# A change to a kernel

A Trainium2 kernel in raw Bass. Each change is traced through the code before it is run; then its result is given, and at the end why.

## The inputs

From the reference program:

~~~python
D_MODEL = 1024
BATCH = 1
SEQ = 512
DEPTH = 2
DEC_BATCH = 8
DEC_SEQ = 1
PAST_LEN = 256
PAGE_SIZE = 128
N_A = DEPTH // 2
N_B = DEPTH - N_A
HEAD_DIM = 64
N_HEADS = D_MODEL // (2 * HEAD_DIM)
QK_DIM = N_HEADS * 2 * HEAD_DIM
V_DIM = N_HEADS * 2 * HEAD_DIM
D_FF = ((8 * D_MODEL // 3 + 255) // 256) * 256
CONV_WIDTH = 31
ROPE_THETA = 10000.0
Q_BLOCK = 128
EPS = 1e-6
LAMBDA_STD = 0.1
kernel_name = "yoco_conformer_diffattn_step"
_drawn_inputs = setup_inputs
def setup_inputs(seed: int = 0) -> dict:
    key = jax.random.key(seed)
    ks = jax.random.split(key, 32)
    n_pages = PAST_LEN // PAGE_SIZE
    n_pool = (DEC_BATCH * n_pages * 5) // 4
    f32 = jnp.float32
    nrm = lambda k, shape, s: jax.random.normal(k, shape, f32) * s
    gain = lambda k, shape: 1.0 + 0.02 * jax.random.normal(k, shape, f32)
    page_table = jax.random.permutation(ks[5], n_pool)[:DEC_BATCH * n_pages]
    page_table = page_table.reshape(DEC_BATCH, n_pages).astype(jnp.int32)
    return {
        "x_prompt": nrm(ks[0], (BATCH, SEQ, D_MODEL), 1.0),
        "x_sample": nrm(ks[1], (DEC_BATCH, DEC_SEQ, D_MODEL), 1.0),
        "state_conv": nrm(ks[2], (N_A, DEC_BATCH, CONV_WIDTH - 1, D_MODEL), 0.5),
        "cache_k": nrm(ks[3], (n_pool, PAGE_SIZE, N_HEADS, 2 * HEAD_DIM), 1.0),
        "cache_v": nrm(ks[4], (n_pool, PAGE_SIZE, N_HEADS, 2 * HEAD_DIM), 1.0),
        "page_table": page_table,
        "norm_ffn": gain(ks[6], (DEPTH, 2, D_MODEL)),
        "ffn_w_in": nrm(ks[7], (DEPTH, 2, D_MODEL, 2 * D_FF), D_MODEL ** -0.5),
        "ffn_w_out": nrm(ks[8], (DEPTH, 2, D_FF, D_MODEL), D_FF ** -0.5),
        "norm_mix": gain(ks[9], (DEPTH, D_MODEL)),
        "conv_w_in": nrm(ks[10], (N_A, D_MODEL, 2 * D_MODEL), D_MODEL ** -0.5),
        "conv_b_in": nrm(ks[11], (N_A, 2 * D_MODEL), 0.02),
        "conv_dw": nrm(ks[12], (N_A, CONV_WIDTH, D_MODEL), CONV_WIDTH ** -0.5),
        "conv_dw_b": nrm(ks[13], (N_A, D_MODEL), 0.02),
        "conv_ln_g": gain(ks[14], (N_A, D_MODEL)),
        "conv_ln_b": nrm(ks[15], (N_A, D_MODEL), 0.02),
        "conv_w_out": nrm(ks[16], (N_A, D_MODEL, D_MODEL), D_MODEL ** -0.5),
        "conv_b_out": nrm(ks[17], (N_A, D_MODEL), 0.02),
        "kv_norm": gain(ks[18], (D_MODEL,)),
        "w_kv": nrm(ks[19], (D_MODEL, QK_DIM + V_DIM), D_MODEL ** -0.5),
        "w_q": nrm(ks[20], (N_B, D_MODEL, QK_DIM), D_MODEL ** -0.5),
        "lambda_q1": nrm(ks[21], (N_B, HEAD_DIM), LAMBDA_STD),
        "lambda_k1": nrm(ks[22], (N_B, HEAD_DIM), LAMBDA_STD),
        "lambda_q2": nrm(ks[23], (N_B, HEAD_DIM), LAMBDA_STD),
        "lambda_k2": nrm(ks[24], (N_B, HEAD_DIM), LAMBDA_STD),
        "subln_g": gain(ks[25], (N_B, 2 * HEAD_DIM)),
        "w_o": nrm(ks[26], (N_B, V_DIM, D_MODEL), V_DIM ** -0.5),
        "norm_final": gain(ks[27], (D_MODEL,)),
    }
def setup_inputs(seed=0):
    import zlib
    import numpy as np
    out = dict(_drawn_inputs(seed))
    spreads = {}
    factors = {'norm_ffn': 3.76,
     'norm_mix': 2.667,
     'conv_b_in': 2.754,
     'conv_ln_g': 3.259,
     'conv_ln_b': 2.867,
     'kv_norm': 2.906,
     'lambda_q1': 4.077,
     'lambda_k1': 6.874,
     'subln_g': 41.346,
     'norm_final': 9.702,
     'conv_b_out': 5.392}
    for name, (base, spread) in spreads.items():
        noise = np.random.default_rng([zlib.crc32(name.encode()), seed]).standard_normal(out[name].shape)
        drawn = base * np.exp(spread * noise) if base else spread * noise
        out[name] = __import__('jax').numpy.asarray(drawn.astype(out[name].dtype))
    for name, factor in factors.items():
        out[name] = (out[name] * factor).astype(out[name].dtype)
    return out
~~~

## The kernel

This version passes the check below. Parts that the changes do not touch are left out, as marked.

~~~python
import math
from contextlib import ExitStack
import numpy as np
import concourse.bass as bass
from concourse import mybir
from concourse.alu_op_type import AluOpType as ALU
F32 = mybir.dt.float32
F32R = mybir.dt.float32r
BF16 = mybir.dt.bfloat16
I32 = mybir.dt.int32
ACT = mybir.ActivationFunctionType
AX = mybir.AxisListType
P = 128
D = 1024
KD = D // P
SEQ = 512
NS = 8
T = SEQ + NS
HALF = T // 2
FF = 2816
KF = FF // P
HEADS = 8
HD = 64
CW = 31
PAST = 256
PAGE = 128
NPG = PAST // PAGE
NPOOL = NS * NPG * 5 // 4
EPS = 1e-6
SCALE = HD ** -0.5
LAM_INIT = 0.8 - 0.6 * math.exp(-0.3 * 1)
KW = KF // 2
MIX = KF - KD
NEG = -1.0e30
VEC = {}
# ... lines 36 to 40 left out
NVEC = _at
C_ID, C_ROT, C_MASK, C_PAIR, C_EVEN, C_ODD = 0, P, 2 * P, 3 * P, 3 * P + HD, 3 * P + HD + 1
NCST = C_ODD + 1
DVE_TAPS, PE_TAPS, ACT_TAPS = 18, 6, 7
# ... lines 45 to 50 stand in the diff
        self.groups = chunks // 4
        self.chunk0 = self.unit0 = self.pair0 = self.h0 = self.set = self.next = None
def plan(w_in, w_out, c_in, c_out, w_kv, w_q, w_o):
    def pair(w, half):
        v = w.rearrange("(k p) (a m c) -> a p m k c", p=P, a=2, c=P)
        return lambda g, c: v[(c % 2) ^ half, :, 2 * g + c // 2, :, :]
# ... lines 57 to 68 left out
    chunk = unit = pairs = h = sets = 0
# ... lines 70 to 83 left out
def trunk(nc, xT, vec_d, cst_d, rope_d, lam_d, stateT, state, cache_k, cache_v, pages, w_in, w_out, c_in, c_out,
          w_kv, w_q, w_o, y_d, conv_d, new_state_d, k_d, v_d, vs_d):
    q_dram = nc.dram_tensor("q_dram", (HEADS, NS * P), F32, kind="Internal").ap()
    phases = plan(w_in, w_out, c_in, c_out, w_kv, w_q, w_o)
    KIND = {}
# ... lines 89 to 91 left out
    with ExitStack() as ctx:
        def sb(name, shape, dt=F32):
            return ctx.enter_context(nc.sbuf_tensor(name, shape, dt))
        def sem(name):
            return ctx.enter_context(nc.semaphore(name))
        cursor = [-(-nc.sbuf_base // 32) * 32]
        top = cursor[0]
        def place(name, shape, dt=F32, at=None):
            size = int(np.prod(shape[1:])) * (2 if dt == BF16 else 4)
            if at is None:
                at = cursor[0]
# ... lines 103 to 121 left out
        cst = place("cst", [P, NCST])
# ... lines 123 to 144 left out
        junk, = (place("junk", [P, P], at=where["vec"][0] + VEC["dw"] * 4),)
        XG, HH, HL = where["xg_hi"][0], where["h_hi"][0], where["h_lo"][0]
        room = MIX * T * 4
        def over(base, size, items):
            made, at = [], base
            for name, shape in items:
                made.append(place(name, shape, at=at))
                at = where[name][1]
            assert at <= base + size, (items, at - base - size)
            return made
        lam_row, lam_prod = over(HH, room, [("lam_row", [1, 4, HD]), ("lam_prod", [1, 2, HD])])
        conv, made_0 = over(HL, room, [("conv", [P, KD, T]), ("made_0", [P, ACT_TAPS - 1, SEQ])])
        glu, conv_b, tail, diag, made_1 = over(HH, room, [
            ("glu", [P, 2, CW - 1 + T]), ("conv_b", [P, SEQ]), ("tail", [P, KD, CW - 1 + NS]), ("diag", [P, 2, PE_TAPS, P]),
            ("made_1", [P, ACT_TAPS, SEQ])])
        STATE_TILES = 4
        past, = over(HH + (KF - STATE_TILES) * T * 4, STATE_TILES * T * 4, [("past", [P, KD, CW - 1, NS])])
# ... lines 162 to 168 stand in the diff
        cs_q, kprod = over(HL + KF * T * 4 - late, late, [("cs_q", [P, 2, T]), ("kprod", [P, NPG * BATCH, P])])
# ... lines 170 to 179 stand in the diff
        ps_rot = ps_all[:, 6:8, 0:HALF]
        q_bank = ps_all[:, 5:6, 0:HALF].broadcast_to([P, 2, HALF])
        def halves(ap):
            return ap.rearrange("p (a b) -> p a b", a=2)
# ... lines 184 to 226 left out
        dve_self = sem("dve_self")
        in_kt, in_vt = sem("in_kt"), sem("in_vt")
        vec_in = sem("vec_in")
        x_in = [sem(f"x_in{i}") for i in range(4)]
# ... lines 231 to 236 stand in the diff
        scores_done = sem("scores_done")
        max_done = sem("max_done")
        exp_done = sem("exp_done")
        a_done = sem("a_done")
        aT_done = sem("aT_done")
        aT_copied = sem("aT_copied")
        o_done = sem("o_done")
        o_taken, o_var, o_inv, o_normed, o_turned = sem("o_taken"), sem("o_var"), sem("o_inv"), sem("o_normed"), sem("o_turned")
        o_hi_made = sem("o_hi_made")
        o_lo_made = sem("o_lo_made")
        kprod_done = sem("kprod_done")
        kred_done = sem("kred_done")
        d_new, d_scores, d_max, d_exp, d_weights = (sem(n) for n in ("d_new", "d_scores", "d_max", "d_exp", "d_weights"))
        d_turned, d_turned_read, d_out, d_squared, d_stat, d_normed = (
            sem(n) for n in ("d_turned", "d_turned_read", "d_out", "d_squared", "d_stat", "d_normed"))
# ... lines 252 to 269 left out
        def groups(engine, ph, body, first=False, last=False):
# ... lines 271 to 292 left out
        def col(name, i):
            at = VEC[name] + i
            return vec[:, at:at + 1] if isinstance(at, int) else vec[:, bass.ds(at, 1)]
        def at(tensor, m):
# ... lines 297 to 305 left out
        EARLY = 5
        LN_DIRECT = 5
        ln_sq = [t_out[:, 0, :], t_out[:, 1, :], t_act[:, 1, :]]
        Q0 = KIND["q"][0].unit0
# ... lines 310 to 318 stand in the diff
        def diagonal(m, i):
            return diag[:, (m + i // PE_TAPS) % 2 if isinstance(m, int) else m, i % PE_TAPS, :]
        products = [[made_0[:, i, :] for i in range(ACT_TAPS - 1)] + [sq[:, 0, 0:SEQ]],
                    [made_1[:, i, :] for i in range(ACT_TAPS)]]
# ... lines 323 to 325 left out
        def _(sp):
            def load_chunk(ph, g, c):
                n = ph.chunk0 + 4 * g + c
                if not (isinstance(n, int) and n < 4):
                    wait_then_address(sp, weights_ready, n - 3)
                dst = raw[:, c, 0:ph.tiles * P].rearrange("p (k c) -> p k c", c=P)
                sp.dma_start(dst, ph.weights(g, c)).then_inc(raw_full[c], 16)
            def load_k(i, page_ids):
                h, j = divmod(i, 2)
                if i >= 2:
                    sp.wait_ge(kprod_done, i - 1)
                for g in range(NPG):
                    for b in range(BATCH):
                        pg = page_ids[NPG * (BATCH * j + b) + g]
# ... lines 340 to 348 stand in the diff
                sp.dma_start(qb[:, :, :].rearrange("p b f -> p (b f)"), q_dram[h:h + 1, :].broadcast_to([P, NS * P])
                             ).then_inc(qb_full, 16)
            def load_v(n, i, page_ids):
                if n:
                    sp.wait_ge(v_page_used, i // NPG + 1)
                strip = cache_v[bass.ds(page_ids[i], 1), :, n * SEQ:(n + 1) * SEQ].rearrange("a t f -> (a t) f")
                sp.dma_start(v_pages[:, i, :], strip).then_inc(v_page_full[i], 16)
            def queries(ph):
# ... lines 357 to 361 left out
                sp.wait_ge(chunk_used, ph.chunk0)
                page_ids = [sp.value_load(pages_s[0:1, i:i + 1], min_val=0, max_val=NPOOL - 1) for i in range(NS * NPG)]
# ... lines 364 to 367 left out
                for h in range(HEADS):
                    pass_q(h)
                    if h == 6:
                        sp.wait_ge(chunk_used, ph.chunk0 + ph.chunks)
# ... lines 372 to 385 left out
            sp.dma_start(vec[:, :], vec_d).then_inc(vec_in, 16)
            for i in range(len(x_in)):
                k = slice(i * KD // len(x_in), (i + 1) * KD // len(x_in))
                if i < 2:
                    half = slice(i * KD // 2, (i + 1) * KD // 2)
                    dst = raw[:, 0, i * KD // 2 * P:(i + 1) * KD // 2 * P].rearrange("p (k c) -> p k c", c=P)
                    sp.dma_start(dst, first_chunk.weights(0, 0)[:, half, :]).then_inc(raw_full[0] if i else first_half, 16)
                sp.dma_start(x[:, k, :], xT[:, k, :]).then_inc(x_in[i], 16)
            load_chunk(first_chunk, 0, 1)
            sp.dma_start(cst[:, :], cst_d).then_inc(inputs, 16)
            sp.dma_start(lam_row[0:1, :, :], lam_d).then_inc(inputs, 16)
            sp.dma_start(pages_s[0:1, :], pages).then_inc(inputs, 16)
            load_chunk(first_chunk, 0, 2)
            load_chunk(first_chunk, 0, 3)
            sp.dma_start(past[:, :, :, :], stateT).then_inc(in_state, 16)
# ... lines 401 to 412 left out
            sp.wait_ge(kv_out, N_KV_OUT)
            sp.wait_ge(out_done, N_OUT)
        @block.tensor
        def _(pe):
            def chunk(ph, g, c, between=(), tiles=None, halves=(0, 1), to=None):
                n = ph.chunk0 + 4 * g + c
                u = ph.unit0 + (4 * g + c if ph.per == 1 else 2 * g + c // 2)
                part = c % ph.per
                slot = c % 2 if ph.per == 1 else c // 2
                tiles = tiles or range(ph.tiles)
                very_first = isinstance(n, int) and n == 0
                if very_first:
                    pe.wait_ge(first_lo, 1)
                else:
                    pe.wait_ge(weights_ready, n + 1)
                if part == 0 and not (isinstance(u, int) and u < 2):
                    pe.wait_ge(drained, u - 1)
                opening = isinstance(g, int) and g == 0 and (c < ph.per or ph.kind == "conv_out" and c == 1) and ph.kind != "v"
                last_v = ph.kind == "v" and g == ph.groups - 1 and c == 3
                for k in tiles:
                    if very_first and k == KD // 2:
                        pe.wait_ge(weights_ready, 1)
                    if k in between:
                        between[k]()
                    kk = part * ph.tiles + k
                    if ph.kind == "down":
                        hi, lo, need = h_hi[:, kk], h_lo[:, kk], (h_ready, ph.h0 - KF + kk + 1)
                    elif ph.kind == "conv_out":
                        hi, lo, need = h_hi[:, MIX + kk], h_lo[:, MIX + kk], (h_ready, ph.h0 - KD + kk + 1)
                    elif ph.kind == "o":
                        hi, lo, need = h_hi[:, MIX + kk], h_lo[:, MIX + kk], (o_lo_made, HEADS + halves[-1])
                    else:
                        hi, lo, need = xg_hi[:, kk], xg_lo[:, kk], (xg_ready, KD * ph.set + kk + 1)
                    if opening:
                        pe.wait_ge(*need)
                    for i, (w, m) in enumerate(((w_hi, hi), (w_hi, lo), (w_lo, hi))):
                        for s in halves:
                            mm = nc.tensor.matmul(to[:, s, :] if to else unit[slot][:, s, :], w[:, c % 2, k * P:(k + 1) * P],
                                                  m[:, s * HALF:(s + 1) * HALF], start=kk == 0 and i == 0,
                                                  stop=kk == ph.per * ph.tiles - 1 and i == 2)
                    if last_v and k < KD - 1:
                        mm.then_inc(xg_free, 1)
                if tiles[-1] == ph.tiles - 1:
                    if halves[-1] == 1:
                        mm.then_inc(chunk_used, 1)
                    elif ph.kind == "q":
                        mm.then_inc(half_done, 1)
            def mean(m, src, out):
                for s in range(2):
                    mm = nc.tensor.matmul(out[:, s, :], ones_d[:, :], src[:, s * HALF:(s + 1) * HALF],
                                          start=m == 0, stop=m == KD - 1)
                return mm
            def tap_products(m):
# ... lines 466 to 469 left out
                for i in range(n):
                    if i % PE_TAPS == 0:
                        pe.wait_ge(diag_made, PE_TAPS * m + min(i + PE_TAPS, n))
                    mm = nc.tensor.matmul(ps_all[:, 4 + m % 2, :], diagonal(m, i), glu[:, m % 2, v + i:v + i + SEQ],
                                          start=i == 0, stop=i == n - 1)
                mm.then_inc(pe_tapped, 1)
# ... lines 476 to 480 left out
            def layer_norm(made):
                tap_products(KD - 1)
                for m in range(KD - 3, KD):
                    mm = conv_mean(m)
                mm.then_inc(mean_done, 1)
# ... lines 486 to 491 left out
            def variance(sums, free):
# ... lines 493 to 497 left out
                for s in range(2):
                    mm = nc.tensor.matmul(ps_stat[:, s, :], ones_d[:, :], acc[:, s * HALF:(s + 1) * HALF], start=True, stop=True)
                mm.then_inc(var_done, 1)
# ... lines 501 to 506 left out
            def turn_v(m):
# ... lines 508 to 512 left out
                for t in range(SEQ // P):
                    mm = nc.tensor.transpose(ps_all[:, 6, t * P:(t + 1) * P], t_gate[:, m % 2, t * P:(t + 1) * P],
                                             cst[:, C_ID:C_ID + P])
                mm.then_inc(v_turned, 1)
            def scores(s):
                h, t = divmod(s, SEQ // P)
                keys = (t + 1) * P
                if t == 0:
                    pe.wait_ge(rope_done, KD + h + 1)
                if s >= 2:
                    pe.wait_ge(exp_done, s - 1)
                else:
                    pe.wait_ge(drained, Q0 + s + 1)
                for c in range(2):
                    rows = slice(c * HD, (c + 1) * HD)
                    nc.tensor.matmul(ps_all[:, 2 * (s % 2) + c, 0:keys], q_slots[rows, h % Q_SLOTS, t * P:(t + 1) * P],
                                     kT[rows, h, 0:keys], start=True, stop=False)
                for c in range(2):
                    mm = nc.tensor.matmul(ps_all[:, 2 * (s % 2) + c, keys - P:keys], ident_b[:, :], mask_b[:, :],
                                          start=False, stop=True)
                mm.then_inc(scores_done, 1)
            def turn_a(s):
# ... lines 535 to 540 stand in the diff
                mm.then_inc(aT_done, 1)
            def values(s):
                h, t = divmod(s, SEQ // P)
                pe.wait_ge(aT_copied, s + 1)
                if s:
                    pe.wait_ge(o_taken, s)
                for k in range(t + 1):
                    mm = nc.tensor.matmul(ps_all[:, 6, t * P:(t + 1) * P], aT[s % 2][:, k, :],
                                          vT[:, k, h * P:(h + 1) * P], start=k == 0, stop=k == t)
                mm.then_inc(o_done, 1)
            def turn_o(h):
                pe.wait_ge(o_normed, h + 1)
                if h:
                    pe.wait_ge(o_lo_made, h)
# ... lines 555 to 560 stand in the diff
                if i == 0:
                    pe.wait_ge(drained, Q0 + m)
                if i == 2:
                    pe.wait_ge(half_drained, k + 1)
                half = KD // 2
                chunk(ph, m // 4, m % 4, tiles=range(i % 2 * half, (i % 2 + 1) * half), halves=(i // 2,), to=q_bank)
            def sample_scores(n):
                rows, mine = slice(n * HD, (n + 1) * HD), slice(n * BATCH, (n + 1) * BATCH)
                pe.wait_ge(d_new, 1 + 2 * (n + 1))
                pe.wait_ge(o_lo_made, (SCORES_AT[n] - 8) // 4 + 1)
                pe.wait_ge(kred_done, HEADS * (n + 1))
                for g in range(NPG):
                    nc.tensor.matmul(ps_all[rows, 7, g * P:(g + 1) * P], s_dec[:, g, mine].rearrange("p h j -> p (h j)"),
                                     cst[:, C_ID:C_ID + P], start=True, stop=True)
                nc.tensor.matmul(ps_all[rows, 7, PAST:PAST + 1], z_dec[:, mine].rearrange("p h b c -> p (h b c)"),
                                 ones_d[:, 0:1], start=True, stop=True).then_inc(d_scores, 1)
# ... lines 577 to 582 stand in the diff
                nc.tensor.matmul(ps_all[:, 7, 2 * HD:2 * HD + half], p_dec[rows, PAST:PAST + 1].broadcast_to([HD, P]),
                                 cst[rows, C_PAIR + n * half:C_PAIR + (n + 1) * half], start=True, stop=True).then_inc(d_turned, 1)
            def sample_values(n, b):
                pe.wait_ge(d_turned_read, n + 1)
                if n == 0 and b == 0:
# ... lines 588 to 598 stand in the diff
                chunk(q, 0, 0, {EARLY: lambda: variance(sums, (rstd_made, made))})
# ... lines 600 to 606 stand in the diff
                    if s < 4 * (KD - Q_FIRST):
# ... lines 608 to 613 stand in the diff
                            pe.wait_ge(drained, Q0 + Q_FIRST)
                        values(s - 1)
                    h, t = divmod(s - 7, 4)
                    if t == 0 and 0 <= h < HEADS:
# ... lines 618 to 623 stand in the diff
                    if s in TURN_AT:
                        turn_samples(TURN_AT.index(s))
# ... lines 626 to 632 stand in the diff
                o = KIND["o"][0]
                chunk(o, 0, 0, tiles=range(KD // 2), halves=(0,))
                pe.wait_ge(d_inv, 2)
                nc.tensor.matmul(ps_all[:, 4, 0:HD], inv[0:HD, 0:1].broadcast_to([HD, P]), cst[0:HD, C_ID:C_ID + HD],
                                 start=True, stop=True).then_inc(d_spread, 1)
                chunk(o, 0, 0, tiles=range(KD // 2, KD), halves=(0,))
                chunk(o, 0, 1, halves=(0,))
            sums = 0
            made = 0
            for ph in phases:
                if fresh(ph):
                    sums += KD
                def ramp():
                    half = KD // 2
                    chunk(ph, 0, 0, tiles=range(half))
                    for k in range(half):
                        chunk(ph, 0, 1, tiles=range(k, k + 1))
# ... lines 650 to 693 left out
        def _(act):
            def round_hi(ph, g, c):
# ... lines 696 to 700 left out
                nc.scalar.activation(w_hi[:, c % 2, 0:w], raw[:, c, 0:w], ACT.Copy).then_inc(hi_made, 1)
            def ahead(ph, g, c):
                to = coming(ph, g, c)
                if to:
                    round_hi(*to)
            def x_hi(s, m):
                nc.scalar.activation(xg_hi[:, m, :], x[:, m, :], ACT.Copy, scale=gain(s, m)).then_inc(xg_hi_made, 1)
# ... lines 708 to 718 left out
            half = KD // 2 * P
# ... lines 720 to 723 left out
            nc.scalar.activation(w_hi[:, 0, 0:half], raw[:, 0, 0:half], ACT.Copy).then_inc(first_hi, 1)
            for m in range(KD):
# ... lines 726 to 728 left out
                if m == 1:
                    act.wait_ge(raw_full[0], 16)
                    nc.scalar.activation(w_hi[:, 0, half:2 * half], raw[:, 0, half:2 * half], ACT.Copy).then_inc(hi_made, 1)
# ... lines 732 to 739 left out
            nc.scalar.activation(ident_b[:, :], cst[:, C_ID:C_ID + P], ACT.Copy).then_inc(mask_made, 1)
            nc.scalar.activation(mask_b[:, :], cst[:, C_MASK:C_MASK + P], ACT.Copy).then_inc(mask_made, 1)
# ... lines 742 to 744 left out
            def up(ph):
                def body(g):
                    for q in range(2):
# ... lines 748 to 759 left out
                        nc.scalar.activation(at(h_hi, 2 * g + q), t_out[:, q, :], ACT.Copy).then_inc(h_hi_made, 1)
                groups(act, ph, body, first=True, last=True)
            def residual(ph):
                key = (ph.kind, ph.j)
                sums = SUMS_BEFORE[key]
                def body(g):
                    for c in range(4):
# ... lines 767 to 770 left out
                        if c % ph.per == ph.per - 1:
# ... lines 772 to 774 left out
                            if final:
                                nc.scalar.activation(sq[:, slot, :], at(x, m), ACT.Square).then_inc(squared, 1)
# ... lines 777 to 781 left out
                            else:
                                nc.scalar.activation(sq[:, slot, :], at(x, m), ACT.Square).then_inc(squared, 1)
                groups(act, ph, body, last=True)
            def conv_in(ph):
# ... lines 786 to 823 left out
                for m in range(KD):
# ... lines 825 to 827 left out
                    to = sq[:, m % 2, :] if m < LN_DIRECT else ln_sq[m - LN_DIRECT]
                    nc.scalar.activation(to, conv[:, m, :], ACT.Square).then_inc(squared, 1)
                act.dma_start(conv_d, tail[:, :, :]).then_inc(out_done, 16)
                root()
                for m in range(KD):
# ... lines 833 to 836 left out
                    nc.scalar.activation(h_hi[:, MIX + m, :], t_act[:, m % 2, :], ACT.Copy).then_inc(h_hi_made, 1)
            def swap(r, u):
                act.wait_ge(drained, u + 1)
                for b in range(4):
                    to, of = b * (HD // 2), (b ^ 1) * (HD // 2)
                    act.dma_start(t_out[to:to + HD // 2, r % 2, :], t_gate[of:of + HD // 2, r % 2, :]).then_inc(swapped[r % 2], 16)
# ... lines 843 to 854 left out
            def store_v(m):
                act.wait_ge(v_turned, m + 1)
                nc.scalar.activation(v_tok[:, m, :], ps_all[:, 6, :], ACT.Copy).then_inc(v_copied, 1)
# ... lines 858 to 876 left out
            def attention():
                def exps(s):
# ... lines 879 to 882 left out
                    for c in range(2):
                        e = nc.scalar.activation(pr[:, s % 2, c, 0:keys], ps_all[:, 2 * (s % 2) + c, 0:keys], ACT.Exp,
                                                 bias=nmx[:, s % 2, c:c + 1],
                                                 accum_out=lsum[:, s // 4 % 2, s % 4, c:c + 1])
                    e.then_inc(exp_done, 1)
# ... lines 888 to 895 stand in the diff
                    if s + 1 < STEPS:
                        exps(s + 1)
# ... lines 898 to 905 stand in the diff
                        act.wait_ge(d_max, n + 1)
                        nc.scalar.activation(p_dec[rows, :], ps_all[rows, 7, 0:PAST + 1], ACT.Exp, bias=mx_s[rows, 1:2],
                                             accum_out=mx_s[rows, 2:3]).then_inc(d_exp, 1)
                    if 1 <= s <= STEPS:
                        h, t = divmod(s - 1, 4)
                        act.wait_ge(o_done, s)
                        o_t = ps_all[:, 6, t * P:(t + 1) * P]
                        nc.scalar.activation(junk[:, :], o_t, ACT.Square, accum_out=ssq[:, h % 2, t:t + 1])
                        nc.scalar.activation(o_raw[h % 2][:, t, :], o_t, ACT.Copy).then_inc(o_taken, 1)
# ... lines 915 to 918 left out
                    if t == 0 and 0 <= h < HEADS:
                        if h >= HEADS // 2:
                            act.wait_ge(kprod_done, 2 * HEADS - 1 if h == HEADS // 2 else 2 * HEADS)
# ... lines 922 to 924 left out
                act.wait_ge(d_out, 1)
                nc.scalar.activation(dec_sq[:, :], dec_o[:, :], ACT.Square).then_inc(d_squared, 1)
                act.wait_ge(d_normed, 1)
                nc.scalar.activation(h_hi[:, MIX:KF, SEQ:T], dec_n[:, :].rearrange("p (h b) -> p h b", h=HEADS),
                                     ACT.Copy, scale=sub_g[:, 0:1]).then_inc(o_hi_made, 1)
# ... lines 930 to 949 left out
        def _(dve):
# ... lines 951 to 962 left out
            def ahead(ph, g, c):
                to = coming(ph, g, c)
# ... lines 965 to 970 left out
            def rms():
# ... lines 972 to 979 left out
                nc.vector.scalar_tensor_tensor(rstd[:, :], acc[:, :], 1.5, rstd[:, :], ALU.add, ALU.mult).then_inc(rstd_made, 1)
# ... lines 981 to 984 left out
            def first_sum(m):
# ... lines 986 to 988 left out
                nc.vector.tensor_tensor(acc[:, :], acc[:, :], sq[:, m % 2, :], ALU.add).then_inc(summed, 2 if m == 1 else 1)
            half = KD // 2 * P
            dve.wait_ge(first_hi, 1)
            nc.vector.tensor_tensor(w_lo[:, 0, 0:half], raw[:, 0, 0:half], w_hi[:, 0, 0:half], ALU.subtract).then_inc(first_lo, 1)
# ... lines 993 to 1008 left out
            nc.vector.tensor_reduce(lam_s[0:1, 0:2], lam_prod[0:1, :, :], AX.X, ALU.add).then_inc(lam_step, 1)
# ... lines 1010 to 1019 left out
            def up(ph):
# ... lines 1021 to 1032 left out
                def past_taps(g):
# ... lines 1034 to 1036 left out
                    nc.vector.tensor_tensor(weighed[:, :, :], past[:, bass.ds(m, 1)].rearrange("p a j b -> p (a j) b"),
                                            w.unsqueeze(2).broadcast_to([P, CW - 1, NS]), ALU.mult).then_inc(weighed_done, 1)
                    dve.wait_ge(weighed_done, g)
                    to = state_sum[:, bass.ds(m, 1), :].rearrange("p a b -> p (a b)")
                    nc.vector.tensor_reduce(to, weighed[:, :, :].rearrange("p j b -> p b j"), AX.X, ALU.add).then_inc(state_added, 1)
                    dve.wait_ge(state_added, g)
                    nc.vector.tensor_scalar(to, to, col("dw_b", m), None, ALU.add).then_inc(state_ready, 1)
# ... lines 1044 to 1053 left out
            def residual(ph):
                s = SET_AFTER[ph.kind, ph.j]
                def body(g):
                    for c in range(4):
# ... lines 1058 to 1061 left out
                        if last:
                            op, by = {"down": (ALU.mult, 0.5), "o": (ALU.mult, 1.0)}.get(ph.kind) or (ALU.add, col("b_out", m))
                            xm = halves(at(x, m))
                            nc.vector.scalar_tensor_tensor(xm, unit[slot], by, xm, op, ALU.add).then_inc(drained, 1)
                        if c == 3 and isinstance(m, int) and m == KD - 1:
                            sums = SUMS_BEFORE[ph.kind, ph.j] + KD
                            if ph is not last_phase:
                                dve.wait_ge(squared, SQUARES_BEFORE[ph.kind, ph.j] + KD)
                                dve.wait_ge(summed, sums - 1)
                                nc.vector.tensor_tensor(acc[:, :], acc[:, :], sq[:, slot, :], ALU.add).then_inc(summed, 1)
# ... lines 1072 to 1097 left out
            def finish(m, q):
# ... lines 1099 to 1101 left out
                nc.vector.tensor_tensor(a, a, ps_all[:, 4 + q, :], ALU.add).then_inc(conv_done, 1)
            def conv_in(ph):
# ... lines 1104 to 1109 left out
                def body(g):
                    for q in range(2):
# ... lines 1112 to 1117 left out
                        nc.vector.scalar_tensor_tensor(glu[:, q, CW - 1:CW - 1 + T], t_out[:, q, :], col("b_in", m), t_act[:, q, :],
                                                       ALU.add, ALU.mult).then_inc(glu_done, 1)
# ... lines 1120 to 1131 left out
                        nc.vector.tensor_tensor(a, a, b, ALU.add).then_inc(joined, 1)
# ... lines 1133 to 1138 left out
                nc.vector.tensor_tensor(a, a, products[1][0], ALU.add).then_inc(joined, 1)
# ... lines 1140 to 1142 left out
                for m in range(KD):
                    cm = halves(conv[:, m, :])
                    nc.vector.tensor_tensor(cm, cm, ps_rot, ALU.subtract).then_inc(centred, 1)
                for i in range(1, KD - LN_DIRECT):
# ... lines 1147 to 1149 left out
                    nc.vector.tensor_tensor(acc[:, :], acc[:, :] if i > 1 else ln_sq[0], ln_sq[i], ALU.add).then_inc(ln_summed, 1)
# ... lines 1151 to 1197 left out
            def attention():
# ... lines 1199 to 1203 left out
                def combine(s):
# ... lines 1205 to 1211 left out
                    nc.vector.scalar_tensor_tensor(at_n[:, e, 0:keys], pr[:, e, 1, 0:keys], coef[:, e:e + 1], pr[:, e, 0, 0:keys],
                                                   ALU.mult, ALU.add).then_inc(a_done, 1)
# ... lines 1214 to 1220 left out
                def half_query(m, s):
                    q, cols = KIND["q"][0], slice(s * HALF, (s + 1) * HALF)
# ... lines 1223 to 1231 left out
                def own_scores(n):
                    mine = slice(n * BATCH, (n + 1) * BATCH)
                    dve.wait_ge(q_s_made, BATCH * (n + 1))
# ... lines 1235 to 1238 left out
                    for c in range(2):
                        rows = slice(c * HD, (c + 1) * HD)
                        nc.vector.scalar_tensor_tensor(z_dec[rows, mine, :, c], q_s[rows, mine, :], float(D),
                                                       kT[rows, mine, SEQ:T], ALU.mult, ALU.mult).then_inc(d_new, 1)
                def strip_scores(i):
                    h, j = divmod(i, 2)
                    dve.wait_ge(k_full[i % 2], 16 * NPG * BATCH * (h + 1))
# ... lines 1246 to 1249 left out
                    nc.vector.tensor_tensor(kprod[:, :, :].rearrange("p (g b) f -> p g b f", g=NPG), strips, q, ALU.mult
                                            ).then_inc(kprod_done, 1)
                    dve.wait_ge(kprod_done, i + 1)
                    nc.vector.tensor_reduce(s_dec[:, :, h, BATCH * 2 * j:BATCH * 2 * (j + 1)],
                                            kprod[:, :, :].rearrange("p (g b) (c d) -> p g (b c) d", g=NPG, c=2), AX.X, ALU.add
                                            ).then_inc(kred_done, 1)
                def sample_maxima(n):
                    rows = slice(n * HD, (n + 1) * HD)
                    dve.wait_ge(d_scores, n + 1)
                    nc.vector.tensor_reduce(mx_s[rows, 1:2], ps_all[rows, 7, 0:PAST + 1], AX.X, ALU.max, negate=True).then_inc(d_max, 1)
                def sample_weights(n):
                    rows = slice(n * HD, (n + 1) * HD)
                    dve.wait_ge(d_exp, n + 1)
                    link(nc.vector.reciprocal(mx_s[rows, 3:4], mx_s[rows, 2:3]))
                    link(nc.vector.tensor_tensor(mx_s[rows, 0:1], mx_s[rows, 3:4], pairco[rows, :], ALU.mult))
                    nc.vector.tensor_scalar(p_dec[rows, :], p_dec[rows, :], mx_s[rows, 0:1], None, ALU.mult).then_inc(d_weights, 1)
                def take_weights(n):
# ... lines 1267 to 1273 stand in the diff
                dve.wait_ge(in_rope[1], 16)
                whole_query(0)
                next_weights(0)
# ... lines 1277 to 1283 left out
                for s in range(STEPS + 6):
                    if s < STEPS:
                        combine(s)
                    if s + 2 < STEPS:
# ... lines 1288 to 1297 left out
                    if t == 0 and 0 <= h < HEADS:
                        l0 = lsum[:, h % 2, :, 0]
                        link(nc.vector.scalar_tensor_tensor(var[:, 0:SEQ // P], l0, EPS, l0, ALU.mult, ALU.mult))
                        dve.wait_ge(o_taken, SEQ // P * (h + 1))
                        nc.vector.scalar_tensor_tensor(var[:, 0:SEQ // P], ssq[:, h % 2, :], 1.0 / P, var[:, 0:SEQ // P],
                                                       ALU.mult, ALU.add).then_inc(o_var, 1)
                    h, t = divmod(s - 8, 4)
                    if t == 0 and 0 <= h < HEADS:
                        dve.wait_ge(o_hi_made, h + 1)
                        if h == HEADS // 2:
                            dve.wait_ge(rope_done, 2 * KD)
                        nc.vector.scalar_tensor_tensor(h_lo[:, MIX + h, 0:SEQ], ps_all[:, 7, :], sub_g[:, 0:1], h_hi[:, MIX + h, 0:SEQ],
                                                       ALU.mult, ALU.subtract).then_inc(o_lo_made, 1)
                    if s in (SCORES_AT[0] - 3, SCORES_AT[1] - 3):
                        own_scores(s > SCORES_AT[0])
                    if s - 1 in SCORES_AT:
                        sample_maxima(SCORES_AT.index(s - 1))
                    if s - 2 in SCORES_AT:
                        sample_weights(SCORES_AT.index(s - 2))
# ... lines 1317 to 1324 stand in the diff
                nc.vector.tensor_tensor(dec_n[:, :], ps_all[:, 4, 0:HD], dec_o[:, :], ALU.mult).then_inc(d_normed, 1)
                dve.wait_ge(o_hi_made, HEADS + 1)
                nc.vector.scalar_tensor_tensor(h_lo[:, MIX:KF, SEQ:T], dec_n[:, :].rearrange("p (h b) -> p h b", h=HEADS),
                                               sub_g[:, 0:1], h_hi[:, MIX:KF, SEQ:T], ALU.mult, ALU.subtract).then_inc(o_lo_made, 1)
            for ph in phases:
# ... lines 1330 to 1335 left out
                elif ph.kind == "conv_in":
                    conv_in(ph)
                elif ph.kind == "k":
                    rotary(ph)
                elif ph.kind == "q":
# ... lines 1341 to 1350 left out
        def _(pool):
# ... lines 1352 to 1380 left out
            def add_products():
                def into_conv(m):
                    pool.wait_ge(seven_added, 16 * (m + 1))
                    pool.wait_ge(conv_done, m + 1)
                    pool.dma_start(conv[:, m, 0:SEQ], products[m % 2][0], accum_op=ALU.add).then_inc(conv_added, 16)
                for m in range(KD):
                    p, pairs = products[m % 2], shares(m)[2] // 2
                    for i in range(pairs):
                        pool.wait_ge(products_made, ACT_TAPS * m + 2 * i + 2)
                        pool.dma_start(p[2 * i], p[2 * i + 1], accum_op=ALU.add).then_inc(pair_added[i], 16)
# ... lines 1391 to 1394 left out
                    pool.dma_start(p[0], p[2], accum_op=ALU.add).then_inc(four_added, 16)
# ... lines 1396 to 1399 left out
                    pool.dma_start(p[4], p[6], accum_op=ALU.add).then_inc(three_added, 16)
                    pool.wait_ge(four_added, 16 * (m + 1))
                    pool.wait_ge(three_added, 16 * (m + 1))
                    pool.dma_start(p[0], p[4], accum_op=ALU.add).then_inc(seven_added, 16)
            def load_for(ph):
# ... lines 1405 to 1408 left out
                elif ph.kind == "q":
                    pool.dma_start(cs_q[:, :, :], rope_d).then_inc(in_rope[1], 16)
                    pool.wait_ge(kv_out, N_KV_OUT)
                    pool.dma_start(kT[:, :, :], k_d).then_inc(in_kt, 16)
                    pool.dma_start(vT[:, :, :], v_d.rearrange("(t p) f -> p t f", p=P)).then_inc(in_vt, 16)
            def rotary(ph):
                def both(r):
                    pool.wait_ge(sin_done, r + 1)
                    pool.wait_ge(cos_done, r + 1)
                    nc.gpsimd.tensor_tensor(k_new[:, r, :], t_act[:, r % 2, :], t_out[:, r % 2, :], ALU.add).then_inc(rope_done, 1)
# ... lines 1419 to 1425 left out
            def attention():
                def rope(m):
                    r, slot = KD + m, m % Q_SLOTS
# ... lines 1429 to 1432 left out
                    if m >= Q_SLOTS:
                        pool.wait_ge(scores_done, SEQ // P * (m - Q_SLOTS + 1))
                    nc.gpsimd.tensor_tensor(q_s[:, m, :], t_act[:, r % 2, SEQ:T], t_out[:, r % 2, SEQ:T], ALU.add).then_inc(q_s_made, 1)
                    nc.gpsimd.tensor_tensor(q_slots[:, slot, 0:SEQ], t_act[:, r % 2, 0:SEQ], t_out[:, r % 2, 0:SEQ], ALU.add
# ... lines 1437 to 1439 left out
                    power(SEQ // P).then_inc(o_inv, 1)
                    pool.wait_ge(o_inv, h + 1)
                    nc.gpsimd.tensor_tensor(o_raw[h % 2], o_raw[h % 2], inv[:, 0:SEQ // P].unsqueeze(2).broadcast_to([P, SEQ // P, P]),
                                            ALU.mult).then_inc(o_normed, 1)
# ... lines 1444 to 1449 stand in the diff
                    head_power(h)
                pool.wait_ge(d_inv, 1)
                power(1, HD).then_inc(d_inv, 1)
            def power(n, rows=P):
                return nc.gpsimd.tensor_tensor(inv[0:rows, 0:n], var[0:rows, 0:n], minus_half[0:rows, 0:n], ALU.pow)
            for ph in phases:
# ... lines 1456 to 1458 left out
                elif ph.kind == "conv_in":
                    add_products()
                    squares[0] += KD
                elif ph.kind == "k":
                    rotary(ph)
                elif ph.kind == "q":
                    attention()
                elif ph.kind == "v":
                    for m in range(KD):
                        pool.wait_ge(drained, V0 + m + 1)
                        nc.gpsimd.tensor_copy(v_s[:, m, :], t_gate[:, m % 2, SEQ:T]).then_inc(vs_copied, 1)
                else:
                    add_squares()
def kernel(**inputs):
# ... lines 1473 to 1483 left out
    cst = np.concatenate([np.eye(P, dtype=f32), rot, np.where(i[None, :] > i[:, None], NEG, 0.0).astype(f32),
# ... lines 1485 to 1520 left out
~~~

## The check

Each version is built for the chip and then run in the instruction-level simulator with its race detector on. The run must end, and the outputs must be finite and agree with the reference within bounds. A version can fail by a data race, a semaphore race, a deadlock, NaN or inf, wrong values, a read of memory that it has not written, or a refusal by the build. The simulator fills memory that was never written with NaN and refuses most reads of bytes that still belong to an earlier tile.

## Change 1, to the kernel above

~~~diff
--- before.py
+++ after.py
@@ -45,6 +45,7 @@
 LAST_TAPS = (16, 11, 4)
 BATCH = NS // 2
 Q_FIRST, Q_SLOTS = 3, 3
+AT_STEP = BATCH * NS + 1
 class Phase:
     def __init__(self, kind, tiles, chunks, per, weights, j=0):
         self.kind, self.tiles, self.chunks, self.per, self.weights, self.j = kind, tiles, chunks, per, weights, j
@@ -162,7 +163,8 @@
         weighed, = over(where["sq"][0], 2 * T * 4, [("weighed", [P, CW - 1, NS])])
         k_new, = over(HL, room, [("k_new", [P, KD, T])])
         cs_k, v_tok = over(HH, room, [("cs_k", [P, 2, T]), ("v_tok", [P, KD, SEQ])])
-        kT, q_slots, at_n = over(HH, room, [("kT", [P, KD, T]), ("q_slots", [P, Q_SLOTS, T]), ("at_n", [P, 2, SEQ])])
+        kT, q_slots, at_n, q_t = over(HH, room, [("kT", [P, KD, T]), ("q_slots", [P, Q_SLOTS, T]), ("at_n", [P, 2, SEQ]),
+                                             ("q_t", [P, 2, P])])
         vT, pr, qb = over(HL, room, [("vT", [P, SEQ // P, D]), ("pr", [P, 2, 2, SEQ]), ("qb", [P, NS, P])])
         late = (KF - MIX) // 2 * T * 4
         k_strips, = over(HH + KF * T * 4 - late, late, [("k_strips", [P, 2, NPG * BATCH, P])])
@@ -170,10 +172,11 @@
         v_pages, = over(XG, 2 * KD * T * 4, [("v_pages", [P, NS * NPG, SEQ])])
         w_all, = over(where["w_hi"][0], 4 * KW * P * 4, [("w_all", [P, 4, KW * P])])
         aT = [w_all[:, :, KD * P + e * P:KD * P + (e + 1) * P] for e in range(2)]
+        av = pr[:, 0, 0, :]
         own, dec_o, dec_sq, dec_n, z_dec, s_dec, p_dec, at_dec, q_s = over(where["acc"][0], 3 * T * 4, [
             (n, [P, HD]) for n in ("own", "dec_o", "dec_sq", "dec_n")] + [
             ("z_dec", [P, HEADS, NS, 2]), ("s_dec", [P, NPG, HEADS, NS * 2]), ("p_dec", [P, PAST + 1]),
-            ("at_dec", [P, NPG, HD]), ("q_s", [P, HEADS, NS])])
+            ("at_dec", [P, NPG, NS * AT_STEP]), ("q_s", [P, HEADS, NS])])
         ps_all = ctx.enter_context(nc.psum_tensor("ps_all", [P, 8, 512], F32))
         unit = [ps_all[:, 2 * s:2 * s + 2, 0:HALF] for s in range(2)]
         ps_stat = ps_all[:, 4:6, 0:HALF]
@@ -231,6 +234,8 @@
         k_full = [sem(f"k_full{s}") for s in range(2)]
         v_page_full = [sem(f"v_page_full{i}") for i in range(NS * NPG)]
         q_stored, qb_full = sem("q_stored"), sem("qb_full")
+        q_turned, q_copied = sem("q_turned"), sem("q_copied")
+        d_cleared, d_av_copied, d_av_turned = sem("d_cleared"), sem("d_av_copied"), sem("d_av_turned")
         half_done, half_drained = sem("half_done"), sem("half_drained")
         q_s_made = sem("q_s_made")
         v_page_used = sem("v_page_used")
@@ -310,9 +315,11 @@
         K0 = KIND["k"][0].unit0
         V0 = KIND["v"][0].unit0
         STEPS = HEADS * (SEQ // P)
-        SCORES_AT = (12, 28)
-        TURN_AT = (14, 30)
-        V_AT = {23: (0, 0), 24: (0, 2), 25: (0, 4), 26: (0, 6), 32: (1, 0), 33: (1, 2), 34: (1, 4), 35: (1, 6)}
+        SCORES_AT = (12, 26)
+        TURN_AT = (14, 29)
+        V_AT = {22: (0, 0), 23: (0, 1), 24: (0, 2), 25: (0, 3), 26: (0, 4), 27: (0, 5), 28: (0, 6), 29: (0, 7),
+                31: (1, 0), 32: (1, 2), 33: (1, 4), 34: (1, 6)}
+        QUERY_TURN = {1: 1, 2: 2, 6: 3, 10: 4, 14: 5, 18: 6, 22: 7}
         K_AT = {s: i for i, s in enumerate((1, 2, 3, 4, 5, 6, 8, 10, 12, 14, 16, 18, 20, 22, 24, 25))}
         def shares(m):
             return LAST_TAPS if isinstance(m, int) and m == KD - 1 else (DVE_TAPS, PE_TAPS, ACT_TAPS)
@@ -340,9 +347,8 @@
                         strip = cache_k[bass.ds(pg, 1), :, h * P:(h + 1) * P].rearrange("a t f -> (a t) f")
                         sp.dma_start(k_strips[:, i % 2, BATCH * g + b, :], strip).then_inc(k_full[i % 2], 16)
             def pass_q(h):
-                sp.wait_ge(q_s_made, h + 1)
-                sp.dma_start(q_dram[h].rearrange("(b f) -> f b", b=NS), q_s[:, h, :],
-                             allow_slow_non_contiguous=True).then_inc(q_stored, 16)
+                sp.wait_ge(q_copied, h + 1)
+                sp.dma_start(q_dram[h].rearrange("(b f) -> b f", b=NS), q_t[0:NS, h % 2, :]).then_inc(q_stored, 16)
                 sp.wait_ge(q_stored, 16 * (h + 1))
                 if h:
                     sp.wait_ge(kprod_done, 2 * h)
@@ -535,6 +541,10 @@
                 pe.wait_ge(a_done, s + 1)
                 if s:
                     pe.wait_ge(aT_copied, s)
+                if s - 1 in QUERY_TURN:
+                    pe.wait_ge(q_copied, QUERY_TURN[s - 1] + 1)
+                if s == 0:
+                    pe.wait_ge(q_copied, 1)
                 for k in range(s % (SEQ // P) + 1):
                     mm = nc.tensor.transpose(ps_all[:, 4, k * P:(k + 1) * P],
                                              at_n[:, s % 2, k * P:(k + 1) * P], cst[:, C_ID:C_ID + P])
@@ -555,6 +565,9 @@
                 for t in range(SEQ // P):
                     mm = nc.tensor.transpose(ps_all[:, 7, t * P:(t + 1) * P], o_raw[h % 2][:, t, :], cst[:, C_ID:C_ID + P])
                 mm.then_inc(o_turned, 1)
+            def turn_q(m):
+                pe.wait_ge(q_s_made, m + 1)
+                nc.tensor.transpose(ps_all[0:NS, 4, 3 * P:4 * P], q_s[:, m, :], cst[:, C_ID:C_ID + P]).then_inc(q_turned, 1)
             def piece(s):
                 ph, (k, i) = KIND["q"][0], divmod(s, 4)
                 m = Q_FIRST + k
@@ -577,6 +590,7 @@
             def turn_samples(n):
                 rows, half = slice(n * HD, (n + 1) * HD), HD // 2
                 pe.wait_ge(d_weights, n + 1)
+                pe.wait_ge(o_lo_made, (TURN_AT[n] - 8) // 4 + 1)
                 for g in range(NPG):
                     nc.tensor.matmul(ps_all[:, 7, g * HD:g * HD + half], p_dec[rows, g * P:(g + 1) * P],
                                      cst[rows, C_PAIR + n * half:C_PAIR + (n + 1) * half], start=True, stop=True)
@@ -588,11 +602,10 @@
                     pe.wait_ge(drained, Q0 + KD)
                 for g in range(NPG):
                     pe.wait_ge(v_page_full[NPG * b + g], 16 * (n + 1))
-                for h in range(BATCH):
-                    at = n * HD // 2 + h * NS + b
-                    for g in range(NPG):
-                        mm = nc.tensor.matmul(ps_all[:, 5, at:at + 1], v_pages[:, NPG * b + g, h * P:(h + 1) * P],
-                                              at_dec[:, g, at:at + 1], start=g == 0, stop=g == NPG - 1)
+                cols = BATCH * NS
+                for g in range(NPG):
+                    mm = nc.tensor.matmul(ps_all[n * cols:(n + 1) * cols, 5, :], at_dec[:, g, b * cols:(b + 1) * cols],
+                                          v_pages[:, NPG * b + g, :], start=b == 0 and g == 0, stop=b == NS - 1 and g == NPG - 1)
                 mm.then_inc(v_page_used, 1)
             def attention():
                 q = KIND["q"][0]
@@ -600,7 +613,7 @@
                 chunk(q, 0, 1)
                 pe.wait_ge(in_kt, 16)
                 pe.wait_ge(mask_made, 2)
-                chunk(q, 0, 2, {KD - 3: lambda: scores(0), KD - 1: lambda: scores(1)}, to=ps_rot)
+                chunk(q, 0, 2, {KD - 4: lambda: turn_q(0), KD - 3: lambda: scores(0), KD - 1: lambda: scores(1)}, to=ps_rot)
                 for s in range(STEPS + 4):
                     if s + 2 < STEPS:
                         scores(s + 2)
@@ -608,6 +621,8 @@
                         piece(s)
                     if s < STEPS:
                         turn_a(s)
+                    if s in QUERY_TURN:
+                        turn_q(QUERY_TURN[s])
                     if 1 <= s <= STEPS:
                         if s == 1:
                             pe.wait_ge(in_vt, 16)
@@ -618,6 +633,8 @@
                         for n in range(2):
                             if TURN_AT[n] < s <= TURN_AT[n] + 4:
                                 pe.wait_ge(d_turned_read, n + 1)
+                            elif SCORES_AT[n] < s <= TURN_AT[n]:
+                                pe.wait_ge(d_exp, n + 1)
                         turn_o(h)
                     if s in SCORES_AT:
                         sample_scores(SCORES_AT.index(s))
@@ -626,7 +643,15 @@
                     if s in V_AT:
                         n, b = V_AT[s]
                         sample_values(n, b)
-                        sample_values(n, b + 1)
+                        if n:
+                            sample_values(n, b + 1)
+                pe.wait_ge(d_av_copied, 1)
+                pe.wait_ge(o_taken, STEPS)
+                for h in range(HEADS):
+                    at_f = h % BATCH * P
+                    mm = nc.tensor.matmul(ps_all[:, 6, h * NS:(h + 1) * NS], av[0:HD, at_f:at_f + P],
+                                          cst[0:HD, C_ID + h * NS:C_ID + (h + 1) * NS], start=True, stop=True)
+                mm.then_inc(d_av_turned, 1)
                 pe.wait_ge(d_squared, 1)
                 nc.tensor.matmul(ps_all[0:HD, 4, 0:1], dec_sq[:, :], ones_d[:, 0:1], start=True, stop=True
                                  ).then_inc(d_stat, 1)
@@ -888,8 +913,14 @@
                 def next_query(m):
                     ahead(KIND["q"][0], m // 4, m % 4)
                     swap(KD + m, Q0 + m)
+                def copy_q(m):
+                    act.wait_ge(q_turned, m + 1)
+                    if m >= 2:
+                        act.wait_ge(q_stored, 16 * (m - 1))
+                    nc.scalar.activation(q_t[0:NS, m % 2, :], ps_all[0:NS, 4, 3 * P:4 * P], ACT.Copy).then_inc(q_copied, 1)
                 next_query(0)
                 next_query(1)
+                copy_q(0)
                 exps(0)
                 next_query(2)
                 for s in range(STEPS + 5):
@@ -898,8 +929,12 @@
                     if s < STEPS:
                         keys = (s % 4 + 1) * P
                         act.wait_ge(aT_done, s + 1)
+                        if s in QUERY_TURN:
+                            act.wait_ge(q_turned, QUERY_TURN[s] + 1)
                         nc.scalar.activation(aT[s % 2][:, 0:s % 4 + 1, :], ps_all[:, 4, 0:keys].rearrange("p (k c) -> p k c", c=P),
                                              ACT.Copy).then_inc(aT_copied, 1)
+                    if s in QUERY_TURN:
+                        copy_q(QUERY_TURN[s])
                     if s - 1 in SCORES_AT:
                         n = SCORES_AT.index(s - 1)
                         rows = slice(n * HD, (n + 1) * HD)
@@ -1267,7 +1302,12 @@
                     half = HD // 2
                     cols = slice(n * half, (n + 1) * half)
                     dve.wait_ge(d_turned, n + 1)
-                    nc.vector.tensor_copy(at_dec[:, :, cols], ps_all[:, 7, 0:NPG * HD].rearrange("p (g c) -> p g c", c=HD)[:, :, 0:half])
+                    dve.wait_ge(d_cleared, 1)
+                    if n:
+                        dve.wait_ge(v_page_used, NS)
+                    for g in range(NPG):
+                        to = at_dec[:, g, :].rearrange("p (b c) -> p b c", c=AT_STEP)[:, :, 0:BATCH * NS:NS]
+                        nc.vector.tensor_copy(to, ps_all[:, 7, g * HD:g * HD + half].rearrange("p (h b) -> p b h", h=BATCH))
                     nc.vector.tensor_tensor(own[:, cols], ps_all[:, 7, 2 * HD:2 * HD + half],
                                             v_s[:, n * BATCH:(n + 1) * BATCH, :].rearrange("p h b -> p (h b)"), ALU.mult
                                             ).then_inc(d_turned_read, 1)
@@ -1317,8 +1357,10 @@
                     if s - 1 in TURN_AT:
                         take_weights(TURN_AT.index(s - 1))
                 dve.wait_ge(v_page_used, 2 * NS)
+                nc.vector.tensor_copy(av[0:HD, :], ps_all[0:HD, 5, :]).then_inc(d_av_copied, 1)
+                dve.wait_ge(d_av_turned, 1)
                 dve.wait_ge(d_turned_read, 2)
-                nc.vector.tensor_tensor(dec_o[:, :], ps_all[:, 5, 0:HD], own[:, :], ALU.add).then_inc(d_out, 1)
+                nc.vector.tensor_tensor(dec_o[:, :], ps_all[:, 6, 0:HD], own[:, :], ALU.add).then_inc(d_out, 1)
                 dve.wait_ge(d_stat, 1)
                 nc.vector.tensor_scalar(var[0:HD, 0:1], ps_all[0:HD, 4, 0:1], D / P, EPS, ALU.mult, ALU.add).then_inc(d_inv, 1)
                 dve.wait_ge(d_spread, 1)
@@ -1444,6 +1486,8 @@
                 pool.wait_ge(in_rope[1], 16)
                 for m in range(Q_FIRST):
                     rope(m)
+                    if m == 0:
+                        nc.gpsimd.memset(at_dec[:, :, :], 0.0).then_inc(d_cleared, 1)
                 for h in range(HEADS):
                     if h + Q_FIRST < KD:
                         rope(h + Q_FIRST)
~~~

### Trace

1. Hunks in order.
- `AT_STEP = 33`.
- `q_t` [P,2,P] goes into the HH room.
- `av` aliases `pr[:, 0, 0, :]`; `at_dec` grows to [P,2,264], which moves `q_s`.
- Five semaphores are added.
- `SCORES_AT`, `TURN_AT` and `V_AT` change; `QUERY_TURN` is new.
- `pass_q` stores `q_t` rows.
- `turn_a` gets `q_copied` waits; `turn_q` writes bank 4, columns 384:512.
- `turn_samples` gets an `o_lo_made` wait.
- `sample_values` becomes 512-wide matmuls into bank 5.
- `turn_o` (bank 7) gets a `d_exp` wait.
- A final turn goes through bank 6.
- ACT gets `copy_q`, DVE scatters into `at_dec` and copies `av`, and Pool clears `at_dec`.

2. Space. HH room is 14·520·4 = 29120 B; kT 16640 + q_slots 6240 + at_n 4096 + q_t 1024 = 28000 B, which fits. The acc area is 6240 B: 1024 + 512 + 1024 + 1028 + 2112 + 256 = 5956 B. If `place` rounds 1028 up to 1056, the total is 5984. It fits.

3. Does the early memset of `at_dec` (bytes 3616 to 5728 with 1028 rounded up to 1056) hit a live buffer such as `rstd`? The placement lines are left out. Before the change `s_dec` lay at 1536..2560 and was written from step 1, and `q_s` lay from about 4100 and was written by every `rope`. Both reach into the second and third T-sized parts while queries were still being drained, so a T-wide `rstd` cannot be there. `acc` and the squares are consumed before `drained`, and `rope(0)` and the memset come after that chain. Closed as far as the printed lines show.

4. Scatter indices. `to` addresses b·33 + 8h = 32b + (8h + b). Block b, columns `b * cols:(b + 1) * cols`, therefore holds weights only at column 8h + b. The largest is 255, inside 264. The source `(h b) -> p b h` has shape [P,8,4], equal to `to`. All other columns are zero from the memset, which DVE awaits with `dve.wait_ge(d_cleared, 1)`. The second round rewrites exactly the same addresses, so no stale weight remains.

5. `sample_values` output: stationary [128,32], moving [128,512], rows 32n..32n+31 of bank 5, 512 fp32, one full bank. `start` holds only at b=0, g=0. For n=1 it clears bits only in partitions 32..63, since the Trainium skill's PSUM page makes the zero region bank × written quadrant. Row 32n + 8h + b is head 4n+h, sample b. The strip for n holds those four heads. Nothing else writes bank 5 between `drained, Q0 + KD` and DVE's copy into `av`. Correct.

6. Final turn. `av[0:HD, at_f:at_f + P]` transposed against identity columns h·8..h·8+7 picks rows of head h, with at_f = (h%4)·128, and gives column h·8+b. `own` uses the same (h b) order. Unselected rows are finite and multiplied by zero. Bank 6: PE waits `o_taken, STEPS`, so ACT has finished reading; DVE reads after `d_av_turned`. `av` slot 0 of `pr` was last written for s=30 and read by `combine(30)`; PE waited for its `a_done` in `turn_a(30)`, ahead of the last matmuls whose `v_page_used` DVE awaits before the copy. The s=31 exponentials use slot 1. Closed.

7. Can `take_weights(1)` overwrite weights still being read, or deadlock? At DVE step 30 it waits `v_page_used, NS` = 8. `V_AT` has n=0 at PE steps 22..29, eight single increments. PE step 29 needs `d_weights` 2 and `o_lo_made` (29−8)//4+1 = 6, both from DVE step 28. PE step 31 `turn_o(6)` then waits `d_turned_read` 2 from DVE 30. No cycle. For n=1, steps 31..34 give two each, total 16, matching `2 * NS`.

8. Bank 7. `turn_o(h)` runs at 7, 11, 15, 19, 23, 27, 31, 35. `sample_scores(1)` at 26 waits `o_lo_made` 5, all five turned so far. `turn_o(5)` at 27 would overwrite the scores; the new branch, 26 < 27 ≤ 29, waits `d_exp` 2, after the maximum and the exponential have read. ACT posts it at step 27 before its later output work; DVE posts `d_max` 2 at step 27, needing only scores(29), which PE issues at the top of step 27. Then `turn_samples(1)` at 29 waits `o_lo_made` 6. For n=0, `turn_samples(0)` at 14 waits 2, and `turn_o(2)` at 15 waits `d_turned_read` 1. Closed.

9. Bank 4. Does `turn_q` meet `turn_a` or ACT? Turn steps 1, 2, 6, 10, 14, 18, 22 have s%4 of 1 or 2, so `turn_a(s)` uses at most columns 0:384. ACT's read of the whole block waits `q_turned`, so PE has finished writing the bank. The next `turn_a` waits `q_copied`: s=2 needs 2, s=3 needs 3, and s=0 needs 1. PE's writes of a step and ACT's reads of them alternate. `turn_q(0)` follows `variance` because `q_s_made` depends on drained data that used its result. Closed.

10. `q_t` reuse: `copy_q(m)` waits `q_stored, 16 * (m - 1)`, stores 0..m−2, so slot m%2 is free. SP runs one store at a time, waiting on each, so the count is unambiguous. `q_dram[h]` is (b f), and row b of `q_t` is the transposed query of sample b; the broadcast into `qb` keeps its meaning. A transpose of [128,8] into [8,128] is legal.

11. Does `turn_q` wait for work that comes later? m=0 sits one tile before `scores(0)`, which waits for the same `rope`. For m=1 ACT's `next_query(1)` precedes its loop and Pool's `rope(1)` precedes its loop over the heads, so it is likely early enough. For m=2, `values(0)` at step 1 already waits `drained, Q0 + Q_FIRST`, and ACT's `next_query(2)` precedes its loop. For m=3, pieces end at step 3 and step 4's piece waits for the drain; `turn_q(3)` is at 6. The same gap of three steps repeats to m=7 at 22. ACT's in-loop `next_query` and the step of DVE's rotary are left out; a swap later than ACT step 6 would be a cycle, and nothing printed places it there.

12. The K path: strips for h=1..7 are at DVE 3, 5, 8, 12, 16, 20, 24; turns at 1, 2, 6, 10, 14, 18, 22 precede each by at least two steps. SP's `kprod_done, 2 * h` for h=7 needs 14, DVE step 22, whose maximum needs only scores(24), issued at the head of PE step 22. `sample_scores(1)` needs `kred_done` 16 from DVE 25, before PE 26. `own_scores(1)` at 23 needs `q_s_made` 8, already needed by `turn_q(7)` at 22. V pages for n=0 follow `h == 6` and q chunks used at step 19. Pool's `rope(7)` waits on scores(19), issued at PE 17, and on head 3's power, which is earlier. Closed.

13. Neighbours: the DVE copies into `at_dec` carry no increment, but the following `own` product on the same engine carries `d_turned_read`. The Trainium skill's PSUM page calls the VectorE queue strict FIFO, and engine-attached increments fire on completion; the earlier instructions thus precede it. Pool touches only SBUF here.

14. Forecast: no fault was established. The riskiest new access is the bank 4 sharing of `turn_q` with ACT's weight copy, closed by `act.wait_ge(q_turned, QUERY_TURN[s] + 1)` together with the `q_copied` waits in `turn_a`. The residual risk is a wait cycle in the hidden query scheduling. A pass is expected.

Verdict before the run: it passes the check (chance of passing: 80 in 100).

### Result

The version passed the check. It also gave the right result on a Trainium2 chip.

## Why change 1 passed

A near version failed with a data race:

~~~text
PsumBankConflict: PSUM bank conflict (core 0): Activation READ(ps_all) and the earlier PE WRITE(ps_all) both use PSUM bank 4, partitions 0-31, and nothing orders them: the earlier instruction is PE instruction #11737 and engine Activation is only synchronized with PE instructions through #11736.
Prior Instruction I-7065 :  PE Matmult wait:S[q_s_made]>=2 out=[dt.float32@ps_all_set+2432:[[4096, 8], [1, 128]]] in=[dt.float32@cst_64_set:[[450, 128], [1, 128]], dt.float32@q_s_119_set+8:[[64, 128], [1, 8]]] start_tensor_calc=True stop_tensor_calc=True is_transpose=True tile_size=(128, 32) tile_position=(0, 0)  update:S[q_turned]++1
[cut]
~~~

From that version to this one:

~~~diff
--- before.py
+++ after.py
@@ -930,4 +930,6 @@
                         keys = (s % 4 + 1) * P
                         act.wait_ge(aT_done, s + 1)
+                        if s in QUERY_TURN:
+                            act.wait_ge(q_turned, QUERY_TURN[s] + 1)
                         nc.scalar.activation(aT[s % 2][:, 0:s % 4 + 1, :], ps_all[:, 4, 0:keys].rearrange("p (k c) -> p k c", c=P),
                                              ACT.Copy).then_inc(aT_copied, 1)
~~~

It holds because ACT's read of bank 4 waits for both PE writers. At `s` = 1, PE runs `turn_a(1)`, then `turn_q(1)`, which writes columns 384:512 of bank 4 on partitions 0 to 7. ACT copies columns 0:256 of the same bank into `aT[1]`. Disjoint columns give no protection: the message names bank 4, partitions 0-31, and the Trainium skill's PSUM page counts collisions by bank × quadrant.

The near version waited only for `aT_done`, which `turn_a` attaches to its last transpose, ahead of `turn_q` in PE's order. Its message fits: the PE Matmult waits `S[q_s_made]>=2`, reads `q_s_119_set+8` (m = 1) and writes `ps_all_set+2432`, which is 4·512 + 384. The Activation READ is synchronized only through PE #11736, one before #11737; #11736 is likely the last transpose of `turn_a(1)`. The line `act.wait_ge(q_turned, QUERY_TURN[s] + 1)` moves the wait behind `turn_q`.

In the other direction, `pe.wait_ge(q_copied, QUERY_TURN[s - 1] + 1)` holds the next `turn_a` until `copy_q` has read. The rule comes from the message and that page; the order comes from the code.

The trace in hindsight. The forecast was right. Step 9 decided it, and step 14 named the very line that the near version lacked.

Step 3 is false in "Both reach into the second and third T-sized parts": parts begin at 0, 2080 and 4160, so `s_dec` at 1536..2560 reaches the first and second, and only `q_s` at 4128..4384 reaches the second and third. Its conclusion about `rstd` rested on left-out placement. Steps 11 and 12 rested on left-out lines for ACT's `next_query` and DVE's use of `K_AT`. Recounting the other steps found no wrong number.

The pass settles the doubts about early clearing and a wait cycle for this build; the chip run also gave the right result.

To carry over. When a change adds a PE write to a PSUM bank that another engine reads in the same step, check that the reader waits for the last PE write to that bank and quadrant, even where the columns are disjoint, and that the next PE write waits for the last read.
